# A change to a kernel

A Trainium2 kernel in Tile. Each change is traced through the code before it is run; then its result is given, and at the end why.

## The inputs

From the reference program:

~~~python
D_MODEL = 1024
BATCH = 1
SEQ = 1024
DEPTH = 1
RWKV_HEADS = 8
RWKV_HEAD_DIM = 64
RWKV_WIDTH = RWKV_HEADS * RWKV_HEAD_DIM
DECAY_LORA = 64
AAA_LORA = 64
GATE_LORA = 160
RWKV_SIZES = (RWKV_WIDTH, RWKV_WIDTH, RWKV_WIDTH, DECAY_LORA, AAA_LORA, GATE_LORA)
RWKV_COLS = sum(RWKV_SIZES)
RWKV_GN_EPS = 64e-5
LRU_WIDTH = 512
LRU_BLOCKS = 8
LRU_BLOCK_DIM = LRU_WIDTH // LRU_BLOCKS
CONV_WIDTH = 4
LRU_C = 8.0
ATTN_HEAD_DIM = 64
DILATION_PAIRS = ((128, 1), (512, 4), (2048, 16))
N_GROUPS = len(DILATION_PAIRS)
HEADS_PER_GROUP = 4
ATTN_HEADS = N_GROUPS * HEADS_PER_GROUP
ATTN_WIDTH = ATTN_HEADS * ATTN_HEAD_DIM
ATTN_OUT_WIDTH = HEADS_PER_GROUP * ATTN_HEAD_DIM
BLK = 128
N_BUCKETS = 32
MAX_DISTANCE = 2048
NEG_INF = -1e30
N_BRANCHES = 3
D_FF = 4 * D_MODEL
RMS_EPS = 1e-6
IN_SIZES = (RWKV_COLS, LRU_WIDTH, LRU_WIDTH, ATTN_WIDTH, ATTN_WIDTH, ATTN_WIDTH, N_BRANCHES * D_MODEL)
D_IN = sum(IN_SIZES)
kernel_name = 'hybrid_rwkv7_rglru_dilated_attn_block'
~~~

The reference program's inputs, by name, type and shape:

~~~text
x: float32 [1, 1024, 1024]
rel_bias: float32 [32, 12]
norm_mix_g: float32 [1, 1024]
w_in: float32 [1, 1024, 8224]
rwkv_mu: float32 [1, 1824]
rwkv_w0: float32 [1, 512]
rwkv_w_up: float32 [1, 64, 512]
rwkv_a0: float32 [1, 512]
rwkv_a_up: float32 [1, 64, 512]
rwkv_g_up: float32 [1, 160, 512]
rwkv_k_k: float32 [1, 512]
rwkv_k_a: float32 [1, 512]
rwkv_r_k: float32 [1, 8, 64]
rwkv_ln_g: float32 [1, 512]
rwkv_ln_b: float32 [1, 512]
proj_a: float32 [1, 512, 1024]
conv_w: float32 [1, 4, 512]
conv_b: float32 [1, 512]
lru_wa: float32 [1, 8, 64, 64]
lru_ba: float32 [1, 512]
lru_wx: float32 [1, 8, 64, 64]
lru_bx: float32 [1, 512]
lru_lambda: float32 [1, 512]
proj_b: float32 [1, 512, 1024]
q_norm_g: float32 [1, 64]
k_norm_g: float32 [1, 64]
proj_c: float32 [1, 256, 1024]
w_out: float32 [1, 1024, 1024]
norm_mlp_g: float32 [1, 1024]
mlp_up: float32 [1, 1024, 4096]
mlp_down: float32 [1, 4096, 1024]
~~~

## The kernel

This version passes the check below. Parts that the changes do not touch are left out, as marked.

~~~python
import math
from contextlib import ExitStack, nullcontext
import numpy as np
import concourse.bass as bass
import concourse.tile as tile
from concourse import mybir
from concourse._compat import with_exitstack
F32 = mybir.dt.float32
F32R = mybir.dt.float32r
AF = mybir.ActivationFunctionType
ALU = mybir.AluOpType
AX = mybir.AxisListType
PSUM = bass.MemoryType.PSUM
DRAM = bass.MemoryType.DRAM
P = 128
T = 1024
D = 1024
KT = D // P
H = 512
DFF = 4096
RW = 512
LW = 512
KAPPA = math.exp(-0.5)
GN_EPS = 64e-5
RMS_EPS = 1e-6
NEG = -1e30
C_R, C_K, C_V, C_W, C_G = 0, 512, 1024, 1536, 1664
C_BX, C_BY, C_Q, C_KK, C_VV, C_Z = 1824, 2336, 2848, 3616, 4384, 5152
DILS = (1, 4, 8)
C_R_COLS = 320
N_BUCKETS = 32
MAX_DISTANCE = 2048
EW = 384
def _bucket(d):
    me = N_BUCKETS // 2
    d = np.maximum(d, 0)
    large = me + (
        np.log(np.maximum(d, 1).astype(np.float32) / np.float32(me))
        / np.float32(math.log(MAX_DISTANCE / me))
        * np.float32(N_BUCKETS - me)
    ).astype(np.int32)
    large = np.minimum(large, N_BUCKETS - 1)
    return np.where(d < me, d, large)
# ... lines 44 to 47 left out
    ones_blk = (p // 64 == q // 64).astype(np.float32)
    headsel = (p // 64 == np.arange(2)[None, :]).astype(np.float32)
    g = np.concatenate([eye, ones_blk, headsel], 1)
    pt, qt = p % 64, q % 64
    m_w = np.where(q < 64, pt < qt, pt <= qt).astype(np.float32)
# ... lines 53 to 55 left out
    m_b = ((pt // 16) == (qc // 16)).astype(np.float32)
# ... lines 57 to 63 left out
        bk = _bucket(np.maximum(rel, 0) * dil)
# ... lines 65 to 68 left out
PAR_ROWS = {}
# ... lines 70 to 82 left out
N_PAR_A, N_PAR = _par_layout()
def inv_sqrt(nc, dst, src, scale, eps, v, y, t):
    V = nc.vector
    V.tensor_scalar(v, src, scale, eps, ALU.mult, ALU.add)
    nc.scalar.activation(y, v, AF.Sqrt)
    V.reciprocal(y, y)
    V.tensor_tensor(t, y, y, ALU.mult)
    V.tensor_tensor(t, t, v, ALU.mult)
    V.tensor_scalar(t, t, -0.5, 1.5, ALU.mult, ALU.add)
    V.tensor_tensor(dst, y, t, ALU.mult)
def spread(S, dst, src):
    for h in range(2):
        s = src(h)
        n = dst.shape[1]
        S.dma_start(dst[64 * h : 64 * h + 64, :], bass.AP(tensor=s.tensor, offset=s.offset, ap=[[0, 64], [1, n]]))
@with_exitstack
def hybrid_block(ctx, tc, io, out, dbg=None):
    nc = tc.nc
    V, A, G, S, PE = nc.vector, nc.scalar, nc.gpsimd, nc.sync, nc.tensor
    dbg = dbg or {}
    cp = ctx.enter_context(tc.tile_pool(name="cp", bufs=1))
    wp = ctx.enter_context(tc.tile_pool(name="wp", bufs=1))
    dr = ctx.enter_context(tc.tile_pool(name="dr", bufs=1, space=DRAM))
    pg = ctx.enter_context(tc.tile_pool(name="pg", bufs=2, space=PSUM))
    pw = ctx.enter_context(tc.tile_pool(name="pw", bufs=1, space=PSUM))
    def psum(tag, bufs, name):
        return pw.tile([P, 512], F32, tag=tag, name=name, bufs=bufs)
    ya_d = dr.tile([RW, T], F32, name="ya_d")
    yb_d = dr.tile([LW, T], F32, name="yb_d")
    yc_d = dr.tile([P, T], F32, name="yc_d")
    eb_d = dr.tile([3, 12, EW], F32, name="eb_d")
    bias_d = dr.tile([3, 4, P, EW], F32, name="bias_d")
    ss_d = dr.tile([3, 8, T], F32, name="ss_d")
    rk_d = dr.tile([3, 64, P], F32, name="rk_d")
    cw_d = dr.tile([2, 3, 16, P], F32, name="cw_d")
    v_d = dr.tile([3, 8, P, 256], F32, name="v_d")
    qk_d = dr.tile([3, 2, 2, P, T], F32, name="qk_d")
    io = dict(io)
    io["st_d"] = dr.tile([3, 2, 32, P], F32, name="st_d")
    io["mg_d"] = [dr.tile([KT, P, T], F32, name=f"mg{b}_d") for b in range(2)]
    n_w, w3 = [0], []
    w3p = tc.tile_pool(name="w3", bufs=1, side="right")
    w3.append(w3p.__enter__())
    hpool = tc.tile_pool(name="hT", bufs=1)
    hp = hpool.__enter__()
    hh_t = hp.tile([P, KT, T], F32R, name="hh")
    hl_t = hp.tile([P, KT, T], F32R, name="hl")
    n1 = tc.tile_pool(name="n1", bufs=2)
# ... lines 131 to 133 left out
    def load_x(i):
        xts.append(np1.tile([P, D], F32, tag="xt", name=f"xt{i}", bufs=KT))
        S.dma_start(xts[i], x2d[i * P : (i + 1) * P, :])
    load_x(0)
    cg = cp.tile([P, 258], F32, name="cg")
# ... lines 139 to 141 left out
    ident, ones_blk, headsel = cg[:, 0:128], cg[:, 128:256], cg[:, 256:258]
    par = cp.tile([P, N_PAR], F32, name="par")
    der = cp.tile([P, 64], F32, name="der")
    sst = cp.tile([P, 3, 2, 2, 2, 8], F32, name="sst")
# ... lines 146 to 148 left out
    def load_pars(name, n0, n1, srcs, engine):
        stg = np1.tile([n1 - n0, P], F32, name=f"stg_{name}")
        V.memset(stg, 0.0)
        for key, off, ap in srcs:
            r0 = PAR_ROWS[key] - n0
            engine.dma_start(stg[r0 : r0 + ap.shape[0], off : off + ap.shape[1]], ap)
        def finish():
            pps = pg.tile([P, 512], F32, tag="g", name=f"pps_{name}")
            PE.transpose(pps[:, : n1 - n0], stg, ident[: n1 - n0, : n1 - n0])
            V.tensor_copy(par[:, n0:n1], pps[:, : n1 - n0])
        return finish
    mu = io["rwkv_mu"]
    load_pars("n", 0, 8, [("ng", 0, rows(io["norm_mix_g"]))], A)()
    lru_pars = load_pars("a", 8, N_PAR_A, [(k, 0, rows(io[n])) for k, n in (
        ("cb", "conv_b"), ("ba", "lru_ba"), ("bx", "lru_bx"), ("lam", "lru_lambda"))]
        + [("cw", 0, io["conv_w"].rearrange("o j (r c) -> (o j r) c", c=P))], G)
    def pc(key, i=0, n=P):
        return par[0:n, PAR_ROWS[key] + i : PAR_ROWS[key] + i + 1]
    def prange(key, n):
        return par[:, PAR_ROWS[key] : PAR_ROWS[key] + n]
    def omu(i, n=P):
        return der[0:n, i : i + 1]
    def tiny_rsqrt(pool, dst, src, scale, eps, shape, nm, bufs=2):
        tmp = [pool.tile(shape, F32, tag=f"rs_{t}", name=f"rs{t}_{nm}", bufs=bufs) for t in "vyt"]
        inv_sqrt(nc, dst, src, scale, eps, *tmp)
    def load_w(src, shape, nm):
        raw = wp.tile(shape, F32, tag="wraw", name=f"wr_{nm}", bufs=2)
        S.dma_start(raw, src)
        n_w[0] += 1
        pool, bufs = (w3[-1], 1) if w3 and n_w[0] % 3 == 0 else (wp, 2)
        hi = pool.tile(shape, F32R, tag="whi", name=f"wh_{nm}", bufs=bufs)
        lo = pool.tile(shape, F32R, tag="wlo", name=f"wl_{nm}", bufs=bufs)
        A.copy(hi, raw)
        G.tensor_tensor(lo, raw, hi, ALU.subtract)
        return hi, lo
    def mm3(ps, pairs, first=True, last=True):
        n = len(pairs)
        for i, (lh, ll, rh, rl) in enumerate(pairs):
            PE.matmul(ps, lh, rh, start=first and i == 0, stop=False)
            PE.matmul(ps, lh, rl, start=False, stop=False)
            PE.matmul(ps, ll, rh, start=False, stop=last and i == n - 1)
    def load_cols(w2d, c0, n, nm):
        return load_w(w2d[:, c0 : c0 + n].rearrange("(k p) c -> p k c", p=P), [P, KT, n], nm)
    def gemm_pieces(w2d, c0, n, hh, hl, nm, evac, w=None):
        hi, lo = w or load_cols(w2d, c0, n, nm)
        for hf in range(2):
            ps = pg.tile([P, 512], F32, tag="g", name=f"g_{nm}_{hf}")
            mm3(ps[:n, :], [(hi[:, k, :], lo[:, k, :], hh[hf][:, k, :], hl[hf][:, k, :]) for k in range(KT)])
            evac(ps, hf)
            yield
    def norm_tile(pool, xt, nm, bufs=2):
        xn = pool.tile([P, D], F32, tag="nxn", name=f"xn_{nm}", bufs=bufs)
        ss = pool.tile([P, 1], F32, tag="nss", name=f"ss_{nm}", bufs=2)
        rs = pool.tile([P, 1], F32, tag="nrs", name=f"rs_{nm}", bufs=2)
        A.activation(xn, xt, AF.Square, accum_out=ss)
        tiny_rsqrt(pool, rs, ss, 1.0 / D, RMS_EPS, [P, 1], nm)
        V.tensor_scalar(xn, xt, rs, None, ALU.mult)
        return xn
    def norm_split(xns, gkey, hh, hl, ks, nm):
        for k in ks:
            ps = psum("w", 2, f"nt_{nm}{k}")
            for i in range(4):
                PE.transpose(ps[:, i * P : (i + 1) * P], xns[i][:, k * P : (k + 1) * P], ident)
            gcol = pc(gkey, k)
            last = A.activation(hh[:, k, :], ps, AF.Copy, scale=gcol)
            V.scalar_tensor_tensor(hl[:, k, :], ps, gcol, hh[:, k, :], ALU.mult, ALU.subtract)
        return last
# ... lines 216 to 219 left out
    def norm_half(hf):
        xns = [norm_tile(np1, xts[i], f"m{i}", 4) for i in range(4 * hf, 4 * hf + 4)]
        return norm_split(xns, "ng", hh[hf], hl[hf], range(KT), f"m{hf}")
# ... lines 223 to 226 left out
    def late_pars():
        load_pars("b", N_PAR_A, N_PAR, [("mur", 0, rows(mu[:, 0:1664])), ("mug", 0, mu[:, 1664:1824].rearrange("o (r c) -> (o r) c", c=80))]
            + [(k, 0, rows(io[n])) for k, n in (
                ("w0", "rwkv_w0"), ("a0", "rwkv_a0"), ("kk", "rwkv_k_k"), ("ka", "rwkv_k_a"), ("lng", "rwkv_ln_g"), ("lnb", "rwkv_ln_b"), ("mg", "norm_mlp_g"))]
            + [("rk", 0, io["rwkv_r_k"].rearrange("o (r h) c -> (o r) (h c)", h=2))]
            + [(k, o, io[n]) for k, n in (("qg", "q_norm_g"), ("kg", "k_norm_g")) for o in (0, 64)], S)()
        V.tensor_scalar(der[:, 0:15], prange("mur", 15), -1.0, 1.0, ALU.mult, ALU.add)
        V.tensor_scalar(der[:, 15:19], prange("kk", 4), -1.0, None, ALU.mult)
        V.tensor_scalar(der[:, 19:23], prange("ka", 4), -1.0, 1.0, ALU.mult, ALU.add)
        V.scalar_tensor_tensor(der[:, 23:24], pc("qg"), 0.125, pc("kg"), ALU.mult, ALU.mult)
        for j, key in enumerate(("w0", "a0", "ka", "kk")):
            V.tensor_scalar(der[:, 24 + 4 * j : 28 + 4 * j], prange(key, 4), 0.5, None, ALU.mult)
# ... lines 239 to 252 left out
    with tc.tile_pool(name="vp", bufs=1) as vp:
# ... lines 254 to 261 left out
    def load_pc(m):
        raw = wp.tile([P, 2, 256], F32, tag="wraw", name=f"p2r{m}", bufs=2)
        S.dma_start(raw, io["proj_c"][0][:, m * P : (m + 2) * P].rearrange("(k p) c -> p k c", p=P))
        wh = gt.tile([P, 2, 256], F32R, tag="pwh", name=f"p2h{m}", bufs=1)
        wl = gt.tile([P, 2, 256], F32R, tag="pwl", name=f"p2l{m}", bufs=1)
        A.copy(wh, raw)
        G.tensor_tensor(wl, raw, wh, ALU.subtract)
        return wh, wl
    w3.append(ctx.enter_context(tc.tile_pool(name="w4", bufs=1, side="right")))
    gt_p = tc.tile_pool(name="gt", bufs=1)
    gt = gt_p.__enter__()
    gy = gt
    gy_p = tc.tile_pool(name="gy", bufs=1)
    gy2 = gy_p.__enter__()
    zs = gate_c_z(tc, pieces, gt, ths)
    def fills():
        yield from gate_ab(tc, io, pieces, pg, gt, gy2, wp, ya_d, yb_d, load_w, mm3)
        for cc in range(2):
            yc.append([gt.tile([P, T], F32R, tag=t, name=f"{t}2{cc}", bufs=2) for t in ("yh", "yl")])
        raw = wp.tile([P, T], F32, tag="wraw", name="yr2", bufs=2)
        S.dma_start(raw, yc_d)
        A.copy(yc[0][0], raw)
        V.tensor_tensor(yc[0][1], raw, yc[0][0], ALU.subtract)
        pws.append(load_pc(0))
        for _ in range(4):
            next(zs)
            yield
# ... lines 289 to 298 left out
    mp = tc.tile_pool(name="mh", bufs=1, side="right")
    mhp = mp.__enter__()
    mhi, mlo = ([[mhp.tile([P, H], F32R, name=f"{nm}{k}{hf}") for hf in range(2)] for k in range(KT)] for nm in ("mhi", "mlo"))
# ... lines 302 to 305 left out
def attn_values(tc, io, hh, hl, load_w, mm3, pg, wp, v_d):
    nc = tc.nc
    A, S = nc.scalar, nc.sync
    w_in = io["w_in"][0]
    for g, dil in enumerate(DILS):
# ... lines 311 to 313 left out
        for s in range(8):
# ... lines 315 to 320 left out
            ps = pg.tile([P, 512], F32, tag="g", name=f"v{g}{s}")
            mm3(ps[:, 0:256], [(sel(hh, k), sel(hl, k), wv[k // 4][0][:, k % 4, :], wv[k // 4][1][:, k % 4, :]) for k in range(KT)])
            vo = wp.tile([P, H], F32, tag="vo", name=f"vo{g}{s}", bufs=4)
# ... lines 324 to 326 left out
def attn_qk(tc, pieces, wp, pg, qk_d, cg, sst, ss_d, rk_d):
    nc = tc.nc
    V = nc.vector
    ident = cg[:, 0:128]
    hsel = wp.tile([P, 2], F32R, name="hsel")
    nc.gpsimd.tensor_copy(hsel, cg[:, 256:258])
    for g in range(3):
        for cc in range(2):
            for x, c0 in ((0, C_Q), (1, C_KK)):
                def ev(ps, hf, g=g, cc=cc, x=x):
                    dil = DILS[g]
                    n = H // dil
                    zo = wp.tile([P, dil, n], F32, tag="vo", name=f"zo{g}{cc}{x}{hf}", bufs=4)
                    nc.scalar.copy(zo.rearrange("p r i -> p i r"), ps.rearrange("p (i r) -> p i r", r=dil))
                    nc.sync.dma_start(qk_d[g, x, cc].rearrange("p (r i) -> p r i", r=dil)[:, :, hf * n : hf * n + n], zo)
                    sqh = wp.tile([P, H], F32R, tag="vo", name=f"zqh{g}{cc}{x}{hf}", bufs=4)
                    sql = wp.tile([P, H], F32R, tag="vo", name=f"zql{g}{cc}{x}{hf}", bufs=4)
                    sq = wp.tile([P, H], F32, tag="vo", name=f"zsq{g}{cc}{x}{hf}", bufs=4)
# ... lines 345 to 348 left out
                    ps = pg.tile([P, 512], F32, tag="g", name=f"zss{g}{cc}{x}{hf}")
# ... lines 350 to 355 left out
        tmp = wp.tile([64, 4, P], F32, tag="vo", name=f"rq{g}", bufs=4)
# ... lines 357 to 360 left out
        ps = pg.tile([P, 512], F32, tag="g", name=f"rkt{g}")
        nc.tensor.transpose(ps[:, 0:64], r, ident[0:64, 0:64])
        V.tensor_copy(sst[:, g, :, :, :, :].rearrange("p c x h s -> p (c x h s)"), ps[:, 0:64])
def rwkv(tc, io, dbg, gemm, pieces, psum, pc, omu, der, cg, ya_d, tiny_rsqrt, values, qks):
    nc = tc.nc
    V, A, G, S, PE = nc.vector, nc.scalar, nc.gpsimd, nc.sync, nc.tensor
    ident, ones_blk, headsel = cg[:, 0:128], cg[:, 128:256], cg[:, 256:258]
    half = [slice(0, 64), slice(64, 128)]
    with tc.tile_pool(name="rc", bufs=1) as rc, tc.tile_pool(name="rf", bufs=2) as rf, tc.tile_pool(
        name="ru", bufs=2
    ) as ru, tc.tile_pool(name="rt", bufs=2) as rt, tc.tile_pool(name="rd", bufs=2, space=DRAM) as rd:
        cr = rc.tile([P, C_R_COLS], F32, name="cr")
        S.dma_start(cr, io["c_r"])
        m_w = cr[:, 0:128]
        m_ab = cr[:, 0:64]
        i64 = cr[:, 128:192]
        m_q = cr[:, 192:256]
        m_b = cr[:, 256:320]
        rst = rc.tile([P, 256], F32, name="rst")
        V.memset(rst, 1.0)
        V.memset(rst[:, 0::64], 0.0)
        wau = rc.tile([P, RW], F32, name="wau")
        S.dma_start(wau[0:64, :], io["rwkv_w_up"][0])
        S.dma_start(wau[64:128, :], io["rwkv_a_up"][0])
        gu = rc.tile([80, 2, RW], F32, name="gu")
        S.dma_start(gu, io["rwkv_g_up"][0].rearrange("(j p) c -> p j c", p=80))
        uvts = [rc.tile([P, 2, 2, 2, 64], F32, name=f"uvt{b}") for b in range(2)]
        x32ts = [rc.tile([P, 2, P], F32, name=f"x32t{b}") for b in range(2)]
        ltos = [rc.tile([P, 2, P], F32, name=f"lto{b}") for b in range(2)]
        for t in (*uvts, *x32ts, *ltos):
            G.memset(t, 0.0)
        zl = rc.tile([P, 16], F32, name="zl")
        def shift_evac(dst, mui, mucol, n, zi):
            def ev(ps, hf):
                f = dst(hf)
                A.activation(f, ps[:n, :], AF.Copy, scale=omu(mui, n))
                V.scalar_tensor_tensor(f[:, 1:H], ps[:n, 0 : H - 1], mucol, f[:, 1:H], ALU.mult, ALU.add)
                if hf == 0:
                    V.tensor_copy(zl[:n, zi : zi + 1], ps[:n, H - 1 : H])
                else:
                    V.scalar_tensor_tensor(f[:, 0:1], zl[:n, zi : zi + 1], mucol, f[:, 0:1], ALU.mult, ALU.add)
            return ev
        wa = rc.tile([P, T], F32, name="wa")
        xg = rc.tile([80, 2, T], F32, name="xg")
        def lora():
            gemm(C_W, P, "xwa", shift_evac(lambda hf: wa[:, hf * H : hf * H + H], 12, pc("muw"), P, 12))
            for j in range(2):
                gemm(C_G + 80 * j, 80, f"xg{j}",
                     shift_evac(lambda hf, j=j: xg[:, j, hf * H : hf * H + H], 13 + j, pc("mug", j, 80), 80, 13 + j))
            for hf in range(2):
                sl = slice(hf * H, hf * H + H)
                A.activation(wa[0:64, sl], wa[0:64, sl], AF.Tanh)
                A.activation(xg[:, :, sl], xg[:, :, sl], AF.Sigmoid)
        fs, pins, dpins = {}, [], []
        def stream(nm, p):
            c0, mi = {"k": (C_K, 4), "r": (C_R, 0), "v": (C_V, 8)}[nm]
            def dst(hf):
                f = rf.tile([P, H], F32, tag=f"f{nm}", name=f"f{nm}{p}{hf}", bufs=4 if nm == "v" else 2)
                fs[(nm, p, hf)] = f
                return f
            return pieces(c0 + P * p, P, f"{nm}{p}", shift_evac(dst, mi + p, pc("mu" + nm, p), P, mi + p))
        units = {}
        v4 = lambda t: t.rearrange("p (i t) -> p i t", t=P)
        v44 = lambda t: t.rearrange("p (i c t) -> p i c t", c=2, t=64)
        def phase_a(n):
# ... lines 426 to 430 left out
            t512 = lambda tag, bufs=1: ru.tile([P, H], F32, tag=tag, name=f"{tag}_{u}", bufs=bufs)
# ... lines 432 to 444 left out
            for i in range(4):
                for c in range(2):
                    PE.matmul(ps[half[1 - c], 2 * i : 2 * i + 2], sq[:, i * P + 64 * c : i * P + 64 * c + 64], headsel, start=True, stop=True)
            rn2 = ru.tile([P, 4, 2], F32, tag="rn2", name=f"rn2_{u}")
            V.tensor_scalar(rn2.rearrange("p i h -> p (i h)"), ps[:, 0:8], 1e-24, None, ALU.max)
            V.reciprocal(rn2, rn2)
# ... lines 451 to 458 left out
            wc = ru.tile([P, 8], F32, tag="wc", name=f"wc_{u}")
            V.tensor_copy(wc, en.rearrange("p (c t) -> p c t", t=64)[:, :, 63])
            ar = ru.tile([P, 4, 4, 64], F32, tag="ar", name=f"ar_{u}")
            bk = ru.tile([P, 4, 4, 64], F32, tag="bk", name=f"bk_{u}")
            for c in range(2):
                V.scalar_tensor_tensor(ar[:, :, 1 - c, :], v44(fk)[:, :, c, :], der[:, 15 + p : 16 + p], v44(ecx)[:, :, c, :], ALU.mult, ALU.mult)
            V.tensor_tensor(ec, fk, ec, ALU.mult)
            V.scalar_tensor_tensor(bk[:, :, 1:3, :], v44(ec), der[:, 36 + p : 37 + p], v44(aa), ALU.mult, ALU.mult)
            lt = ru.tile([P, 2, 4, 64], F32, tag="lt", name=f"lt_{u}")
            for h in range(2):
                hs = half[h]
                pm = psum("w", 2, f"m_{u}{h}")
                for i in range(4):
                    for c in range(2):
                        PE.matmul(pm[half[1 - c], 64 * i : 64 * i + 64], bk[hs, i, 1 + c, :], ar[hs, i, 1 - c, :], start=True, stop=True)
                for i in range(4):
                    V.scalar_tensor_tensor(lt[:, h, i, :], pm[:, 64 * i : 64 * i + 64], rn2[:, i, h : h + 1], m_ab, ALU.mult, ALU.mult)
            x16t = ru.tile([P, 8, 64], F32, tag="x16t", name=f"x16t_{u}")
            G.tensor_tensor(x16t, lt.rearrange("p h i t -> p (h i) t"), m_b.unsqueeze(1).to_broadcast([P, 8, 64]), ALU.mult)
            lc = ru.tile([P, 8, 16], F32, tag="lc", name=f"lc_{u}", bufs=1)
            V.tensor_reduce(lc, x16t.rearrange("p m (b t) -> p m t b", t=16), AX.X, ALU.add)
            ltd = rd.tile([8, 8, 16, 16], F32, tag="ltd", name=f"ltd_{u}")
            S.dma_start(ltd.rearrange("m b s t -> (b s) m t"), lc)
            gs = ru.tile([64, 16, 16], F32, tag="gs", name=f"gs_{u}", bufs=1)
            S.dma_start(gs.rearrange("p s t -> p (s t)"), ltd.rearrange("m b s t -> (m b) (s t)"))
            gx = ru.tile([64, 16, 16], F32, tag="gx", name=f"gx_{u}", bufs=1)
            gt = ru.tile([64, 64], F32, tag="gt", name=f"gt_{u}", bufs=1)
# ... lines 486 to 493 left out
            gxd = rd.tile([8, 8, 16, 16], F32, tag="gxd", name=f"gxd_{u}")
            S.dma_start(gxd.rearrange("m b s t -> (m b) (s t)"), gx.rearrange("p s t -> p (s t)"))
            xc = ru.tile([P, 8, 16], F32, tag="lc", name=f"xc_{u}", bufs=1)
            S.dma_start(xc, gxd.rearrange("m b s t -> (b s) m t"))
            V.tensor_tensor(ar[:, :, 2:4, :], v44(fr), v44(en), ALU.mult)
            G.tensor_scalar(aa, aa, der[:, 32 + p : 33 + p], der[:, 19 + p : 20 + p], ALU.mult, ALU.add)
            V.tensor_tensor(bk[:, :, 0::3, :], v44(ec), v44(aa), ALU.mult)
            units[n] = dict(rn2=rn2, wc=wc, ar=ar, bk=bk, lt=lt, x16t=x16t, xc=xc, x16=ru.tile([P, 8, 64], F32, tag="x16", name=f"x16_{u}"), fv=fv,
                            ysb=ru.tile([P, 4, 2, 64], F32, tag="ysb", name=f"ysb_{u}"),
                            st=ru.tile([P, 4, 2, 6], F32, tag="st", name=f"st_{u}", bufs=1),
                            mv=ru.tile([P, 4, 2, 2], F32, tag="mv", name=f"mv_{u}", bufs=1))
        def phase_a2(n):
            d = units[n]
            x16t, xc, x16 = d["x16t"], d["xc"], d["x16"]
            with tc.issue_after(dpins[-1].ins) if dpins else nullcontext():
                V.tensor_tensor(x16t.rearrange("p m (b t) -> p m b t", t=16), xc.unsqueeze(2).to_broadcast([P, 8, 4, 16]),
                                m_b.rearrange("p (b t) -> p b t", t=16).unsqueeze(1).to_broadcast([P, 8, 4, 16]), ALU.mult)
                V.transpose(x16.rearrange("p m t -> p (m t)"), x16t.rearrange("p m t -> p (m t)"))
        def phase_b(n, i, state):
            d = units[n]
            ar, bk, rn2, wc, lt, x16, x16t = (d[k] for k in ("ar", "bk", "rn2", "wc", "lt", "x16", "x16t"))
            w = f"{n}{i}"
# ... lines 516 to 522 left out
            rz = rt.tile([P, 2, 2, 64], F32, tag="rz", name=f"rz_{w}")
            A.copy(rz[:, :, 1, :], v2(pt[:, 0:128]))
            bkt = rt.tile([P, 2, P], F32, tag="bkt", name=f"bkt_{w}")
            A.copy(bkt.rearrange("p c j -> p (c j)"), pt[:, 128:384])
            uvt = uvts[(4 * n + i) % 2]
            for c in range(2):
                V.tensor_copy(uvt[half[c], :, c, 0, :], v2(pt[half[c], 384:512]))
            ws = rt.tile([P, 2, 2, P], F32, tag="ws", name=f"ws_{w}")
            for h in range(2):
                hs = half[h]
                pw_ = psum("w", 2, f"wm_{w}{h}")
                for c in range(2):
                    PE.matmul(pw_[:, c * P : (c + 1) * P], bk[hs, i, 2 * c : 2 * c + 2, :].rearrange("p x t -> p (x t)"),
                              ar[hs, i, 1:3, :] if c == 0 else ar[hs, i, 0::3, :], start=True, stop=True)
                V.tensor_tensor(ws[:, h, :, :], v2(pw_[:, 0:256]), m_w.unsqueeze(1).to_broadcast([P, 2, P]), ALU.mult)
            lto = ltos[(4 * n + i) % 2]
            for q in range(2):
                G.tensor_scalar(lto[64 * q : 64 * q + 32, :, 64 * q + 32 : 64 * q + 64], lt[64 * q : 64 * q + 32, :, i, 32:64],
                                1.0, 1.0, ALU.mult, ALU.mult)
            pq = psum("s", 2, f"q_{w}")
            for h in range(2):
                for q in range(2):
                    PE.matmul(pq[half[q], 64 * h : 64 * h + 64], lt[half[q], h, i, :], x16[half[q], 4 * h + i, :], start=True, stop=True)
            qq = rt.tile([P, 2, 64], F32, tag="qq", name=f"qq_{w}", bufs=1)
            V.tensor_tensor(qq, v2(pq[:, 0:128]), m_q.unsqueeze(1).to_broadcast([P, 2, 64]), ALU.mult)
            px = psum("s", 2, f"x_{w}")
            for h in range(2):
                for q in range(2):
                    PE.matmul(px[half[q], 64 * h : 64 * h + 64], qq[half[q], h, :], x16t[half[q], 4 * h + i, :], start=True, stop=True)
            x32t = x32ts[(4 * n + i) % 2]
            for q in range(2):
                V.tensor_tensor(x32t[half[q], :, half[q]], v2(px[half[q], 0:128]), x16t[half[q], i::4, :], ALU.add)
# ... lines 555 to 563 left out
            z1 = rt.tile([P, 2, 2, 64], F32, tag="z1", name=f"z1_{w}", bufs=1)
# ... lines 565 to 572 left out
            for h in range(2):
                for c in range(2):
                    r = half[1 - c]
                    o = uvt[r, h, c, :, :].rearrange("p x d -> p (x d)")
                    if c == 0:
                        A.activation(o, pz[r, P * h : P * h + P], AF.Copy, scale=rn2[r, i, h : h + 1])
                    else:
                        V.tensor_scalar(o, pz[r, P * h : P * h + P], rn2[r, i, h : h + 1], None, ALU.mult)
# ... lines 581 to 586 left out
            rs = rt.tile([P, 2, P], F32, tag="rs", name=f"rs_{w}", bufs=1)
            dpins.append(V.tensor_tensor(v2(rs[:, 1, :]), v2(pb[1][:, 256:384]), i64.unsqueeze(1).to_broadcast([P, 2, 64]), ALU.add))
            V.tensor_tensor(rs[:, 0, :], pb[0][:, 256:384], ar[:, i, 2:4, :].rearrange("p c t -> p (c t)"), ALU.add)
            for c in range(2):
# ... lines 591 to 596 left out
                ns = rt.tile([P, 64], F32, tag="state", name=f"s_{w}{c}", bufs=3)
# ... lines 598 to 610 left out
        def phase_c(n):
            d = units.pop(n)
            p, hf = n // 2, n % 2
            u = f"{p}{hf}"
            sl = slice(hf * H, hf * H + H)
            cs = slice(p * P, (p + 1) * P)
            ysb, mv = d["ysb"], d["mv"]
            rk = ru.tile([P, H], F32, tag="sq", name=f"rk_{u}", bufs=1)
            for c in range(2):
                V.scalar_tensor_tensor(v44(rk)[:, :, c, :], d["ar"][:, :, 2 + c, :], pc("rk", p), d["bk"][:, :, 3 * c, :], ALU.mult, ALU.mult)
            ps = psum("w", 2, f"bo_{u}")
            PE.matmul(ps, ones_blk, rk, start=True, stop=True)
            ya = ru.tile([P, H], F32, tag="ec", name=f"ya_{u}", bufs=1)
            V.tensor_tensor(ya, ps, d["fv"], ALU.mult)
            rstd = ru.tile([P, 8], F32, tag="rstd", name=f"rstd_{u}", bufs=1)
            tiny_rsqrt(ru, rstd, mv.rearrange("p i h s -> p (i h) s")[:, :, 1], 1.0, GN_EPS, [P, 8], f"gn{u}")
            pt = psum("w", 2, f"yt_{u}")
            for i in range(4):
                for h in range(2):
                    V.tensor_scalar(ysb[:, i, h, :], ysb[:, i, h, :], mv[:, i, h, 0:1], rstd[:, 2 * i + h : 2 * i + h + 1],
                                    ALU.subtract, ALU.mult)
                PE.transpose(pt[:, i * P : (i + 1) * P], ysb[:, i, :, :].rearrange("p h d -> p (h d)"), ident)
            V.scalar_tensor_tensor(ya, pt, pc("lng", p), ya, ALU.mult, ALU.add)
            ps = psum("w", 2, f"g_{u}")
            for j in range(2):
                PE.matmul(ps, gu[:, j, cs], xg[:, j, sl], start=j == 0, stop=j == 1)
            V.scalar_tensor_tensor(ya, ya, pc("lnb", p), ps, ALU.add, ALU.mult)
            S.dma_start(ya_d[cs, sl], ya)
        def streams(p):
            for nm in "krv":
                yield from stream(nm, p)
        def take(it, n):
            for _ in range(n):
                next(it, None)
# ... lines 645 to 647 left out
        phase_a2(0)
        st = None
        for n in range(8):
# ... lines 651 to 654 left out
            for i in range(4):
                st = phase_b(n, i, st)
                if i == 0 and n < 7:
                    phase_a(n + 1)
                if i == 1 and n > 0:
                    phase_c(n - 1)
                if i == 1 and n < 7:
# ... lines 662 to 671 left out
        phase_c(7)
# ... lines 673 to 677 left out
def lru(tc, io, dbg, pieces, psum, pc, der, yb_d, second_half, w0, lru_pars):
    nc = tc.nc
    V, A, G, S, PE = nc.vector, nc.scalar, nc.gpsimd, nc.sync, nc.tensor
    with tc.tile_pool(name="lc", bufs=1) as lc, tc.tile_pool(name="lu", bufs=2) as lu:
        zxs, gels, its = {}, {}, {}
        def start(c, x):
            if x == 0:
                zx = zxs[c] = lu.tile([P, T + 3], F32, tag="zx", name=f"zx{c}", bufs=2)
                V.memset(zx[:, 0:3], 0.0)
                its[(c, 0)] = pieces(C_BX + P * c, P, f"bx{c}", lambda ps, hf: A.copy(zx[:, 3 + hf * H : 3 + hf * H + H], ps), w0.get((c, 0)))
            else:
                gel = gels[c] = lu.tile([P, T], F32, tag="gel", name=f"gel{c}", bufs=2)
                its[(c, 1)] = pieces(C_BY + P * c, P, f"by{c}",
                                     lambda ps, hf: A.activation(gel[:, hf * H : hf * H + H], ps, AF.Gelu_apprx_tanh), w0.get((c, 1)))
# ... lines 692 to 697 left out
        for key in ("wa", "wx"):
            w = lc.tile([P, 4, P], F32, name=f"lru_{key}")
# ... lines 700 to 704 left out
        tl = lambda nm: lc.tile([P, 4], F32, name=f"lt_{nm}")
# ... lines 706 to 726 left out
        for c in range(4):
# ... lines 728 to 733 left out
            xc = lu.tile([P, T], F32, tag="xc", name=f"xc{c}", bufs=1)
# ... lines 735 to 738 left out
            for key, bk in (("wa", "ba"), ("wx", "bx")):
                gt[key] = lu.tile([P, T], F32, tag="g" + key, name=f"g{key}{c}", bufs=1)
# ... lines 741 to 745 left out
            th = lu.tile([P, T], F32, tag="th", name=f"th{c}", bufs=1)
            A.activation(th, gt["wa"], AF.Tanh, scale=spp[:, c : c + 1])
            aa = lu.tile([P, T], F32, tag="laa", name=f"laa{c}", bufs=1)
# ... lines 749 to 758 left out
            yb = lu.tile([P, T], F32, tag="yb", name=f"yb{c}", bufs=1)
# ... lines 760 to 763 left out
def attention(tc, io, dbg, psum, der, cg, yc_d, yc, bias_d, sst, rk_d, cw_d, v_d, qk_d, fill):
    nc = tc.nc
    V, A, G, S, PE = nc.vector, nc.scalar, nc.gpsimd, nc.sync, nc.tensor
    ident, headsel = cg[:, 0:128], cg[:, 256:258]
    gcol = der[:, 23:24]
    with tc.tile_pool(name="ac", bufs=1) as ac, tc.tile_pool(name="au", bufs=2) as au:
        zt, rqks, vts, biases, stats, ogs, pins = {}, {}, {}, {}, {}, {}, []
        def load(cc, g):
            for x in range(2):
                z = zt[(cc, g, x)] = au.tile([P, T], F32, tag=f"z{x}", name=f"z{x}_{g}{cc}", bufs=2)
                S.dma_start(z, qk_d[g, x, cc])
        def prep(cc, g):
            u = f"{g}{cc}"
            bias = biases[(cc, g)] = au.tile([P, 2, 256], F32, tag="bias", name=f"bias{u}", bufs=2)
# ... lines 778 to 781 left out
            for hf in range(2):
                rb = au.tile([P, H], F32, tag="bc", name=f"rb{u}{hf}")
# ... lines 784 to 786 left out
            stats[(cc, g)] = au.tile([P, 2, 2, 8], F32, tag="stat", name=f"stat{u}", bufs=4)
        def tiles(cc, g, sp, po):
# ... lines 789 to 793 left out
            for h in range(2):
                hs = slice(64 * h, 64 * h + 64)
                pl = psum("s", 2, f"l{u}{sp}{h}")
                lg = au.tile([P, 2, 256], F32, tag="lg", name=f"lg{u}{sp}{h}")
                nm = au.tile([P, 2], F32, tag="nm", name=f"nm{u}{sp}{h}")
# ... lines 799 to 815 left out
                ptS = au.tile([P, 2, 2, P], F32, tag="ptS", name=f"ptS{u}{sp}{h}")
# ... lines 817 to 834 left out
        def combine_rows(cc, g):
# ... lines 836 to 838 left out
            st32 = au.tile([32, P], F32, tag="st32", name=f"st32{g}{cc}", bufs=1)
            V.tensor_copy(st32, ps[0:32, 0:P])
            S.dma_start(io["st_d"][g, cc], st32)
            for x in range(2):
                t = rows[(cc, g, x)] = ac.tile([16, P], F32, tag=f"row{g}{x}", name=f"row{g}{x}{cc}")
# ... lines 844 to 847 left out
        def combine(cc):
            E = V if cc else G
# ... lines 850 to 852 left out
            small = lambda nm: ac.tile([16, P], F32, tag=nm, name=f"{nm}{cc}")
# ... lines 854 to 871 left out
            for hf in range(2):
                sl = slice(hf * H, hf * H + H)
                y = ac.tile([P, H], F32, tag="y", name=f"yc{cc}{hf}")
                for g, dil in enumerate(DILS):
                    cb = au.tile([P, H], F32, tag="bc", name=f"cb{cc}{hf}{g}")
# ... lines 877 to 879 left out
                    else:
                        t = au.tile([P, H], F32, tag="lg", name=f"yt{cc}{hf}{g}")
# ... lines 882 to 891 left out
        units = [(cc, g) for cc in range(2) for g in range(3)]
        owed = 0.0
        def filler(n, lag=6):
            nonlocal owed
            owed += n
            while owed >= 1:
                owed -= 1
                with tc.issue_after(pins[-lag].ins) if len(pins) >= lag else nullcontext():
                    next(fill, None)
# ... lines 901 to 904 left out
        for n, (cc, g) in enumerate(units):
            ogs[(cc, g)] = ac.tile([P, T], F32, tag=f"og{g}", name=f"og{g}{cc}", bufs=2 if g == 0 else 1)
            vt = vts[(cc, g)] = au.tile([P, 8, P], F32, tag="vt", name=f"vt{g}{cc}", bufs=1)
# ... lines 908 to 922 left out
def bias_tiles(tc, io, psum, eb_d, bias_d):
    nc = tc.nc
    V, S, PE = nc.vector, nc.sync, nc.tensor
    with tc.tile_pool(name="eb", bufs=1) as ab:
        ce = ab.tile([33, 3 * EW], F32, name="ce")
        S.dma_start(ce, io["c_e"])
        rb = ab.tile([33, 12], F32, name="rb")
        nc.gpsimd.memset(rb, 1.0)
        S.dma_start(rb[0:32, :], io["rel_bias"])
        eb = ab.tile([12, 3, EW], F32, name="eb")
# ... lines 933 to 940 left out
def gate_ab(tc, io, pieces, pg, gt, gy2, wp, ya_d, yb_d, load_w, mm3):
    nc = tc.nc
    V, A, G, S = nc.vector, nc.scalar, nc.gpsimd, nc.sync
    steps = [(b, m) for b in (1, 0) for m in range(KT)]
    ys, wts, ths = {}, {}, {}
    def z_steps(b, m):
        def ev(ps, hf):
            th = ths[(b, m, hf)] = gt.tile([P, H], F32, tag="th", name=f"th{b}{m}{hf}", bufs=4)
            A.activation(th, ps, AF.Tanh, scale=0.5)
        yield from pieces(C_Z + b * D + m * P, P, f"zg{b}{m}", ev)
    def load_y(b):
        for k in range(4):
            raw = wp.tile([P, T], F32, tag="wraw", name=f"yr{b}{k}", bufs=2)
            S.dma_start(raw, (yb_d if b else ya_d)[k * P : (k + 1) * P, :])
            pool = gt if k < 2 else gy2
            h = pool.tile([P, T], F32R, tag="yh", name=f"yh{b}{k}", bufs=2)
            l = pool.tile([P, T], F32R, tag="yl", name=f"yl{b}{k}", bufs=2)
            A.copy(h, raw)
            (G if k % 2 else V).tensor_tensor(l, raw, h, ALU.subtract)
            ys[(b, k)] = (h, l)
    def proj_steps(b, m):
# ... lines 962 to 968 left out
        for hf in range(2):
            sl = slice(hf * H, hf * H + H)
            th = ths.pop((b, m, hf))
            if b == 0:
                tb = gt.tile([P, H], F32, tag="tb", name=f"tb{m}{hf}", bufs=2)
                S.dma_start(tb, io["mg_d"][0][m, :, sl])
            ps = pg.tile([P, 512], F32, tag="g", name=f"pj{b}{m}{hf}")
# ... lines 976 to 986 left out
def gate_c_z(tc, pieces, gt, ths):
    for m in range(KT):
        def ev(ps, hf):
            th = ths[(m, hf)] = gt.tile([P, H], F32, tag="th", name=f"th2{m}{hf}", bufs=4)
            tc.nc.scalar.activation(th, ps, AF.Tanh, scale=0.5)
        yield from pieces(C_Z + 2 * D + m * P, P, f"zg2{m}", ev)
def gates_c(tc, io, psum, gt, zs, ths, mhi, mlo, yc, load_pc, pw, mm3):
    nc = tc.nc
    V, A, G, S = nc.vector, nc.scalar, nc.gpsimd, nc.sync
    for m in range(KT):
# ... lines 997 to 999 left out
        for hf in range(2):
            sl = slice(hf * H, hf * H + H)
            th = ths.pop((m, hf))
            tb = gt.tile([P, H], F32, tag="tb", name=f"tb2{m}{hf}", bufs=2)
# ... lines 1004 to 1012 left out
def tail(tc, io, last, dbg, psum, pg, mh_pool, mhi, mlo, load_w, mm3, gemm_pieces, norm_tile, norm_split, out):
    nc = tc.nc
    V, A, G, S = nc.vector, nc.scalar, nc.gpsimd, nc.sync
    x2d, outd = io["x"][0], out[0]
    with tc.tile_pool(name="x2", bufs=1) as xp:
        x2 = xp.tile([P, 8, D], F32, name="x2")
# ... lines 1019 to 1021 left out
        hh, hl = ([xp.tile([P, KT, H], F32R, name=f"{nm}0")] for nm in ("hh2", "hl2"))
        n2 = tc.tile_pool(name="n2", bufs=2)
        np2 = n2.__enter__()
        xns = {}
        for n in range(4):
# ... lines 1027 to 1029 left out
            for i in range(8):
                ps = psum("s", 2, f"wo{n}{i}") if i % 2 else pg.tile([P, 512], F32, tag="g", name=f"wo{n}{i}")
# ... lines 1032 to 1042 left out
        with tc.tile_pool(name="h2", bufs=1, side="right") as h2:
            hh.append(h2.tile([P, KT, H], F32R, name="hh21"))
            hl.append(h2.tile([P, KT, H], F32R, name="hl21"))
            def second_half():
                norm_split([xns[q] for q in range(4, 8)], "mg", hh[1], hl[1], range(KT), "f1")
                n2.__exit__(None, None, None)
            second_half()
            with tc.tile_pool(name="wd", bufs=1) as wd, tc.tile_pool(name="mu", bufs=2) as mu:
                us = {}
                def up(f):
                    uh = mu.tile([P, T], F32R, tag="uh", name=f"uh{f}", bufs=4)
                    ul = mu.tile([P, T], F32R, tag="ul", name=f"ul{f}", bufs=4)
                    def ev(ps, hf):
                        sl = slice(hf * H, hf * H + H)
                        r = mu.tile([P, H], F32, tag="r", name=f"r{f}{hf}")
                        A.activation(r, ps, AF.Relu)
                        A.activation(uh[:, sl], r, AF.Square)
                        V.tensor_tensor(r, r, r, ALU.mult)
                        G.tensor_tensor(ul[:, sl], r, uh[:, sl], ALU.subtract)
                    [None for _ in gemm_pieces(io["mlp_up"][0], f * P, P, hh, hl, f"up{f}", ev)]
                    us[f] = (uh, ul)
                def down(c):
                    ws = []
                    for f in (2 * c, 2 * c + 1):
                        raw = wd.tile([P, D], F32, tag="draw", name=f"dr{f}", bufs=2)
                        S.dma_start(raw, io["mlp_down"][0][f * P : (f + 1) * P, :])
                        h = wd.tile([P, D], F32R, tag="dhi", name=f"dh{f}", bufs=4)
                        l = wd.tile([P, D], F32R, tag="dlo", name=f"dl{f}", bufs=4)
# ... lines 1071 to 1089 left out
_INS = ['x', 'rel_bias', 'norm_mix_g', 'w_in', 'rwkv_mu', 'rwkv_w0', 'rwkv_w_up', 'rwkv_a0', 'rwkv_a_up', 'rwkv_g_up',
# ... lines 1091 to 1093 left out
def kernel(**inputs):
# ... lines 1095 to 1100 left out
    for name, a in given.items():
        arrays[f"in_{name}_dram"] = a
        io[name] = nc.dram_tensor(f"in_{name}_dram", a.shape, mybir.dt.from_np(a.dtype), kind="ExternalInput").ap()
    out = nc.dram_tensor("out_0_dram", (1, T, D), F32, kind="ExternalOutput").ap()
# ... lines 1105 to 1109 left out
~~~

## The check

Each version is built for the chip and then run in the instruction-level simulator with its race detector on. The run must end, and the outputs must be finite and agree with the reference within bounds. A version can fail by a data race, a semaphore race, a deadlock, NaN or inf, wrong values, a read of memory that it has not written, or a refusal by the build. The simulator fills memory that was never written with NaN and refuses most reads of bytes that still belong to an earlier tile. Tile gives a tile its slot at its first write; tiles of one tag take their slots in the order in which the code first writes them, while other ready work may be reordered; a deadlock over slots is found when the kernel is built.

## Change 1, to the kernel above

~~~diff
--- before.py
+++ after.py
@@ -372,7 +372,6 @@
         cr = rc.tile([P, C_R_COLS], F32, name="cr")
         S.dma_start(cr, io["c_r"])
         m_w = cr[:, 0:128]
-        m_ab = cr[:, 0:64]
         i64 = cr[:, 128:192]
         m_q = cr[:, 192:256]
         m_b = cr[:, 256:320]
@@ -442,12 +441,9 @@
             sq = t512("sq")
             A.activation(sq, fk, AF.Square, scale=pc("kk", p))
             ps = psum("w", 2, f"ss_{u}")
-            for i in range(4):
-                for c in range(2):
-                    PE.matmul(ps[half[1 - c], 2 * i : 2 * i + 2], sq[:, i * P + 64 * c : i * P + 64 * c + 64], headsel, start=True, stop=True)
-            rn2 = ru.tile([P, 4, 2], F32, tag="rn2", name=f"rn2_{u}")
-            V.tensor_scalar(rn2.rearrange("p i h -> p (i h)"), ps[:, 0:8], 1e-24, None, ALU.max)
-            V.reciprocal(rn2, rn2)
+            PE.matmul(ps, ones_blk, sq, start=True, stop=True)
+            V.tensor_scalar(sq, ps, 1e-24, None, ALU.max)
+            V.reciprocal(sq, sq)
             cum = t512("cum")
             for q in range(2):
                 V.tensor_tensor_scan(cum[:, q * 256 : q * 256 + 256], rst, sig[:, q * 256 : q * 256 + 256], 0.0, ALU.mult, ALU.add)
@@ -463,18 +459,37 @@
             for c in range(2):
                 V.scalar_tensor_tensor(ar[:, :, 1 - c, :], v44(fk)[:, :, c, :], der[:, 15 + p : 16 + p], v44(ecx)[:, :, c, :], ALU.mult, ALU.mult)
             V.tensor_tensor(ec, fk, ec, ALU.mult)
-            V.scalar_tensor_tensor(bk[:, :, 1:3, :], v44(ec), der[:, 36 + p : 37 + p], v44(aa), ALU.mult, ALU.mult)
-            lt = ru.tile([P, 2, 4, 64], F32, tag="lt", name=f"lt_{u}")
-            for h in range(2):
-                hs = half[h]
-                pm = psum("w", 2, f"m_{u}{h}")
-                for i in range(4):
+            G.tensor_tensor(sq, sq, aa, ALU.mult)
+            V.scalar_tensor_tensor(bk[:, :, 1:3, :], v44(ec), der[:, 36 + p : 37 + p], v44(sq), ALU.mult, ALU.mult)
+            G.tensor_scalar(aa, aa, der[:, 32 + p : 33 + p], der[:, 19 + p : 20 + p], ALU.mult, ALU.add)
+            V.tensor_tensor(bk[:, :, 0::3, :], v44(ec), v44(aa), ALU.mult)
+            V.tensor_tensor(ar[:, :, 2:4, :], v44(fr), v44(en), ALU.mult)
+            units[n] = dict(wc=wc, ar=ar, bk=bk, fv=fv, x16t=ru.tile([P, 8, 64], F32, tag="x16t", name=f"x16t_{u}"),
+                            x16=ru.tile([P, 8, 64], F32, tag="x16", name=f"x16_{u}"),
+                            ysb=ru.tile([P, 4, 2, 64], F32, tag="ysb", name=f"ysb_{u}"),
+                            st=ru.tile([P, 4, 2, 6], F32, tag="st", name=f"st_{u}", bufs=1),
+                            mv=ru.tile([P, 4, 2, 2], F32, tag="mv", name=f"mv_{u}", bufs=1))
+        def products(n, j):
+            d = units[n]
+            ar, bk = d["ar"], d["bk"]
+            ws = d[("ws", j)] = ru.tile([P, 2, 2, 2, P], F32, tag="ws", name=f"ws_{n}{j}", bufs=3)
+            for q in range(2):
+                i = 2 * j + q
+                for h in range(2):
+                    hs = half[h]
+                    pw_ = psum("w", 2, f"wm_{n}{i}{h}")
                     for c in range(2):
-                        PE.matmul(pm[half[1 - c], 64 * i : 64 * i + 64], bk[hs, i, 1 + c, :], ar[hs, i, 1 - c, :], start=True, stop=True)
-                for i in range(4):
-                    V.scalar_tensor_tensor(lt[:, h, i, :], pm[:, 64 * i : 64 * i + 64], rn2[:, i, h : h + 1], m_ab, ALU.mult, ALU.mult)
-            x16t = ru.tile([P, 8, 64], F32, tag="x16t", name=f"x16t_{u}")
-            G.tensor_tensor(x16t, lt.rearrange("p h i t -> p (h i) t"), m_b.unsqueeze(1).to_broadcast([P, 8, 64]), ALU.mult)
+                        PE.matmul(pw_[:, c * P : (c + 1) * P], bk[hs, i, 2 * c : 2 * c + 2, :].rearrange("p x t -> p (x t)"),
+                                  ar[hs, i, 1:3, :] if c == 0 else ar[hs, i, 0::3, :], start=True, stop=True)
+                    V.tensor_tensor(ws[:, q, h, :, :], pw_[:, 0:256].rearrange("p (c t) -> p c t", c=2), m_w.unsqueeze(1).to_broadcast([P, 2, P]), ALU.mult)
+            for c in range(2):
+                r = half[1 - c]
+                G.tensor_tensor(d["x16t"][r, 4 * j : 4 * j + 4, :], ws[r, :, :, c, 0:64].rearrange("p q h t -> p (q h) t"),
+                                m_b[r].unsqueeze(1).to_broadcast([64, 4, 64]), ALU.mult)
+        def phase_a1(n):
+            d = units[n]
+            x16t = d["x16t"]
+            u = f"{n // 2}{n % 2}"
             lc = ru.tile([P, 8, 16], F32, tag="lc", name=f"lc_{u}", bufs=1)
             V.tensor_reduce(lc, x16t.rearrange("p m (b t) -> p m t b", t=16), AX.X, ALU.add)
             ltd = rd.tile([8, 8, 16, 16], F32, tag="ltd", name=f"ltd_{u}")
@@ -495,13 +510,7 @@
             S.dma_start(gxd.rearrange("m b s t -> (m b) (s t)"), gx.rearrange("p s t -> p (s t)"))
             xc = ru.tile([P, 8, 16], F32, tag="lc", name=f"xc_{u}", bufs=1)
             S.dma_start(xc, gxd.rearrange("m b s t -> (b s) m t"))
-            V.tensor_tensor(ar[:, :, 2:4, :], v44(fr), v44(en), ALU.mult)
-            G.tensor_scalar(aa, aa, der[:, 32 + p : 33 + p], der[:, 19 + p : 20 + p], ALU.mult, ALU.add)
-            V.tensor_tensor(bk[:, :, 0::3, :], v44(ec), v44(aa), ALU.mult)
-            units[n] = dict(rn2=rn2, wc=wc, ar=ar, bk=bk, lt=lt, x16t=x16t, xc=xc, x16=ru.tile([P, 8, 64], F32, tag="x16", name=f"x16_{u}"), fv=fv,
-                            ysb=ru.tile([P, 4, 2, 64], F32, tag="ysb", name=f"ysb_{u}"),
-                            st=ru.tile([P, 4, 2, 6], F32, tag="st", name=f"st_{u}", bufs=1),
-                            mv=ru.tile([P, 4, 2, 2], F32, tag="mv", name=f"mv_{u}", bufs=1))
+            d["xc"] = xc
         def phase_a2(n):
             d = units[n]
             x16t, xc, x16 = d["x16t"], d["xc"], d["x16"]
@@ -511,7 +520,8 @@
                 V.transpose(x16.rearrange("p m t -> p (m t)"), x16t.rearrange("p m t -> p (m t)"))
         def phase_b(n, i, state):
             d = units[n]
-            ar, bk, rn2, wc, lt, x16, x16t = (d[k] for k in ("ar", "bk", "rn2", "wc", "lt", "x16", "x16t"))
+            ar, bk, wc, x16, x16t = (d[k] for k in ("ar", "bk", "wc", "x16", "x16t"))
+            ws = d[("ws", i // 2)][:, i % 2, :, :, :]
             w = f"{n}{i}"
             ti = slice(i * P, (i + 1) * P)
             v2 = lambda ap: ap.rearrange("p (h t) -> p h t", h=2)
@@ -527,31 +537,23 @@
             uvt = uvts[(4 * n + i) % 2]
             for c in range(2):
                 V.tensor_copy(uvt[half[c], :, c, 0, :], v2(pt[half[c], 384:512]))
-            ws = rt.tile([P, 2, 2, P], F32, tag="ws", name=f"ws_{w}")
-            for h in range(2):
-                hs = half[h]
-                pw_ = psum("w", 2, f"wm_{w}{h}")
-                for c in range(2):
-                    PE.matmul(pw_[:, c * P : (c + 1) * P], bk[hs, i, 2 * c : 2 * c + 2, :].rearrange("p x t -> p (x t)"),
-                              ar[hs, i, 1:3, :] if c == 0 else ar[hs, i, 0::3, :], start=True, stop=True)
-                V.tensor_tensor(ws[:, h, :, :], v2(pw_[:, 0:256]), m_w.unsqueeze(1).to_broadcast([P, 2, P]), ALU.mult)
             lto = ltos[(4 * n + i) % 2]
             for q in range(2):
-                G.tensor_scalar(lto[64 * q : 64 * q + 32, :, 64 * q + 32 : 64 * q + 64], lt[64 * q : 64 * q + 32, :, i, 32:64],
+                G.tensor_scalar(lto[64 * q : 64 * q + 32, :, 64 * q + 32 : 64 * q + 64], ws[64 * q : 64 * q + 32, :, 1 - q, 32:64],
                                 1.0, 1.0, ALU.mult, ALU.mult)
             pq = psum("s", 2, f"q_{w}")
             for h in range(2):
                 for q in range(2):
-                    PE.matmul(pq[half[q], 64 * h : 64 * h + 64], lt[half[q], h, i, :], x16[half[q], 4 * h + i, :], start=True, stop=True)
-            qq = rt.tile([P, 2, 64], F32, tag="qq", name=f"qq_{w}", bufs=1)
+                    PE.matmul(pq[half[q], 64 * h : 64 * h + 64], ws[half[q], h, 1 - q, 0:64], x16[half[q], 2 * i + h, :], start=True, stop=True)
+            qq = rt.tile([P, 2, 64], F32, tag="qq", name=f"qq_{w}")
             V.tensor_tensor(qq, v2(pq[:, 0:128]), m_q.unsqueeze(1).to_broadcast([P, 2, 64]), ALU.mult)
             px = psum("s", 2, f"x_{w}")
             for h in range(2):
                 for q in range(2):
-                    PE.matmul(px[half[q], 64 * h : 64 * h + 64], qq[half[q], h, :], x16t[half[q], 4 * h + i, :], start=True, stop=True)
+                    PE.matmul(px[half[q], 64 * h : 64 * h + 64], qq[half[q], h, :], x16t[half[q], 2 * i + h, :], start=True, stop=True)
             x32t = x32ts[(4 * n + i) % 2]
             for q in range(2):
-                V.tensor_tensor(x32t[half[q], :, half[q]], v2(px[half[q], 0:128]), x16t[half[q], i::4, :], ALU.add)
+                V.tensor_tensor(x32t[half[q], :, half[q]], v2(px[half[q], 0:128]), x16t[half[q], 2 * i : 2 * i + 2, :], ALU.add)
             pv = psum("s", 2, f"mv_{w}")
             for h in range(2):
                 for c in range(2):
@@ -561,7 +563,7 @@
             pz = psum("s", 2, f"z1_{w}")
             for h in range(2):
                 PE.matmul(pz[:, P * h : P * h + P], x32t[:, h, :], rz[:, h, :, :].rearrange("p x d -> p (x d)"), start=True, stop=True)
-            z1 = rt.tile([P, 2, 2, 64], F32, tag="z1", name=f"z1_{w}", bufs=1)
+            z1 = rt.tile([P, 2, 2, 64], F32, tag="z1", name=f"z1_{w}")
             A.copy(fl(z1), pz[:, 0:256])
             pe_ = psum("s", 2, f"e_{w}")
             for h in range(2):
@@ -570,21 +572,16 @@
             pz = psum("s", 2, f"z_{w}")
             for h in range(2):
                 PE.matmul(pz[:, P * h : P * h + P], x32t[:, h, :], rz[:, h, :, :].rearrange("p x d -> p (x d)"), start=True, stop=True)
-            for h in range(2):
-                for c in range(2):
-                    r = half[1 - c]
-                    o = uvt[r, h, c, :, :].rearrange("p x d -> p (x d)")
-                    if c == 0:
-                        A.activation(o, pz[r, P * h : P * h + P], AF.Copy, scale=rn2[r, i, h : h + 1])
-                    else:
-                        V.tensor_scalar(o, pz[r, P * h : P * h + P], rn2[r, i, h : h + 1], None, ALU.mult)
+            for c in range(2):
+                r = half[1 - c]
+                (V.tensor_copy if c else A.copy)(uvt[r, :, c, :, :].rearrange("p h x d -> p h (x d)"), v2(pz[r, 0:256]))
             pb = [psum(f"ac{h}", 1, f"ac_{w}{h}") for h in range(2)]
             for h in range(2):
                 for c in range(2):
                     o = slice(256 + 64 * c, 320 + 64 * c)
                     PE.matmul(pb[0][half[h], o], uvt[:, h, c, 1, :], ws[:, h, c, 64:128], start=True, stop=True)
                     PE.matmul(pb[1][half[h], o], uvt[:, h, c, 1, :], bkt[:, c, half[h]], start=True, stop=True)
-            rs = rt.tile([P, 2, P], F32, tag="rs", name=f"rs_{w}", bufs=1)
+            rs = rt.tile([P, 2, P], F32, tag="rs", name=f"rs_{w}")
             dpins.append(V.tensor_tensor(v2(rs[:, 1, :]), v2(pb[1][:, 256:384]), i64.unsqueeze(1).to_broadcast([P, 2, 64]), ALU.add))
             V.tensor_tensor(rs[:, 0, :], pb[0][:, 256:384], ar[:, i, 2:4, :].rearrange("p c t -> p (c t)"), ALU.add)
             for c in range(2):
@@ -645,6 +642,9 @@
         lora()
         take(streams(0), 7)
         phase_a(0)
+        products(0, 0)
+        products(0, 1)
+        phase_a1(0)
         phase_a2(0)
         st = None
         for n in range(8):
@@ -656,9 +656,13 @@
                 st = phase_b(n, i, st)
                 if i == 0 and n < 7:
                     phase_a(n + 1)
+                    products(n + 1, 0)
+                if i == 1 and n < 7:
+                    products(n + 1, 1)
+                    phase_a1(n + 1)
                 if i == 1 and n > 0:
                     phase_c(n - 1)
-                if i == 1 and n < 7:
+                if i == 2 and n < 7:
                     phase_a2(n + 1)
                 if n % 2 == 0 and p < 3:
                     take(nxt, (2, 1, 2, 2)[i])
~~~

### Trace

1. The hunks in order:
   - The `m_ab` view is dropped.
   - The norm becomes one matmul `ones_blk` x `sq` into a "w" bank. `rn2` goes, and `sq` is overwritten with 1/max(.).
   - `sq` is multiplied by `aa` on G and read by the write of `bk[:, :, 1:3, :]`. The other halves of `bk` and `ar` move up. `lt` and its matmuls go, and `units[n]` is filled in `phase_a`.
   - New `products(n, j)` has tag "ws" in `ru` with `bufs=3`, "w" banks, and writes `x16t`.
   - New `phase_a1` holds the DMA round trip; `d["xc"]` is set there.
   - `phase_b` reads `ws` for `lt`, uses indices `2*i+h`, gives `qq`, `z1` and `rs` two slots, and copies `pz` unscaled.
   - The call order is new: `products(n+1, 0)` after i=0; `products(n+1, 1)` and `phase_a1` after i=1, before `phase_c(n-1)`; `phase_a2` after i=2.

2. Is the new matmul legal? `ps` is [128, 512] fp32, 2048 bytes, so exactly one bank, which meets the Trainium skill's PSUM limit of one bank per matmul output. `start=True` begins the group. Row p receives the sum over its own 64-row head, so `sq[p, t]` is 1/max(ss, 1e-24) for that head and token. V reads PSUM once and writes SBUF. `G.tensor_tensor(sq, sq, aa, ALU.mult)` has SBUF operands only. Legal.

3. Does `ws` hold what `lt` held? For c=0 the stationary operand is `bk` slots 0,1 and the moving operand is `ar` slots 1,2. Rows 64:128, columns 0:64 are therefore bk1 by ar1, as in the old `pm[half[1]]`. For c=1 the operands are slots 2,3 and 0,3, so rows 0:64, columns 0:64 are bk2 by ar0, as in the old `pm[half[0]]`. Row half q therefore belongs to c = 1-q, which is what `ws[half[q], h, 1 - q, 0:64]` and the `lto` line use. `m_ab` was columns 0:64 of `m_w`, so the mask is unchanged.

4. Is the factor applied once? The old code scaled `lt` rows and the final `uvt` rows. Now `bk` slots 1,2 carry it, so `ws` and `bkt` carry it and `uvt` is copied plain. Slots 0 and 3, used by `phase_c`, come from `aa` and `ec` without `sq`. G rewrites `aa` after the product into `sq`, and `bk` slots 1,2 read `sq` rather than `aa`. The arithmetic agrees on the printed lines; some lines of `phase_b` are left out.

5. Do the `x16t` indices agree? Strides within `ws` are 512 for q and 256 for h, so (q h) merges with step 256. Block 4j+2q+h equals 2i+h. With j=1, q=1, h=0, i=3 the block is 6, and `phase_b` uses 6. Two j and two c fill all 8 blocks and both halves before `phase_a1` reads them. Names are set in time: `d["xc"]` before `phase_a2`, and `("ws", i // 2)` before `phase_b(n, i)`.

6. Can three "ws" slots suffice? At n=0, ws(0,0) and ws(0,1) take two. After `phase_b(0,0)`, ws(1,0) takes the third. ws(1,1) follows `phase_b(0,1)`, the last reader of ws(0,0). In a middle trip ws(n+1,1) likewise reuses the slot of ws(n,0). The last trip adds none. No cycle in this tag.

7. Do the longer lives of other tags close a cycle? `sq = t512("sq")` has `bufs=1`, and `phase_c` writes `rk` with `tag="sq"`, `bufs=1`, so they share one slot. The first writes in code order are sq(0), sq(1), then after `phase_b(1,0)` sq(2) by `phase_a(2)`, then after `phase_b(1,1)` rk(0) by `phase_c(0)`.

   `ar` and `bk` have the pool's two slots (`ru`, `bufs=2`). When `phase_a(2)` first writes bk(2), the two slots hold bk(0) and bk(1). bk(0) is still to be read by `phase_c(0)`: `d["bk"][:, :, 3 * c, :]` in the op that writes `rk`. ar(0) is read by the same op. So bk(2) and ar(2) wait for rk(0).

   Before the change, sq(2) was last read by the matmuls with `headsel`, which need neither `ar` nor `bk`. Its slot came free, rk(0) was written, bk(0) and ar(0) were released, and ar(2) and bk(2) could follow. Scheduling the ops of `phase_c(0)` that write `rk` ahead of that part of `phase_a(2)` was possible since other ready work may be reordered.

   After the change, the last reader of sq(2) is `V.scalar_tensor_tensor(bk[:, :, 1:3, :], v44(ec), der[:, 36 + p : 37 + p], v44(sq), ...)`, which is also the first write of bk(2).

8. Follow the waits at n=1:
   - sq(2) is released only after the first write of bk(2).
   - That write needs a "bk" slot. bk(1) has readers in `phase_b(1, 2)` and `phase_b(1, 3)`, which come later, and the slot in turn is that of bk(0).
   - bk(0) is released only after the two `rk(0)` ops.
   - rk(0) needs the single "sq" slot, held by sq(2).

   Could rk(0) be written before sq(2)? Tiles of one tag are first written in code order, and `phase_a(n + 1)` at i=0 precedes `phase_c(n - 1)` at i=1, so no. Could bk(2) use the slot of bk(1) instead? Releasing bk(1) needs `phase_c(1)`, whose rk(1) is also of tag "sq" and comes after rk(0). No exit either. For the first trip, n=0, `phase_a(1)` takes the second "bk" slot and no `phase_c` runs, so the cycle is met first with `phase_a(2)`.

9. Remaining places:
   - The "ec" tag, shared by `ya`: ec(2) is held until bk(2) is written, but `ya` comes after `rk` and `rk` does not need it, so alone it closes no cycle.
   - The unscaled `pz` copies read partition half r with out and in shapes [64, 2, 128], legal on V and A.
   - SBUF: "ws" takes 12 KiB in `ru` against 4 KiB in `rt` before, `lt` frees 4 KiB, and `qq`, `z1`, `rs` add about 2.5 KiB. The total cannot be formed from the printed lines.

10. Weighing: arithmetic, indices and masks agree. The one fault is the slot cycle sq(2) → bk(2) → bk(0) → rk(0) → sq(2). It rests on printed lines and holds on every schedule, since first-write order within a tag is fixed. The forecast is a deadlock over slots, found when the kernel is built. Lack of SBUF space is a weaker possibility.

Verdict before the run: it deadlocks (chance of passing: 4 in 100).

### Result

The version deadlocked.

~~~text
DeadlockException: Deadlock detected!
Tile rk_00_2723 (needed by I-2724, InstTensorScalarPtr from kernel.py::617) is waiting for a slot of tag 'sq' of pool 'ru' (bufs=1); all of that tag's slots are held by sq_10_2398.
Tile ar_10_2414 (needed by I-2416, InstTensorScalarPtr from kernel.py::460) is waiting for a slot of tag 'ar' of pool 'ru' (bufs=2); all of that tag's slots are held by ar_00_1536, ar_01_1745.
Tile bk_10_2415 (needed by I-2420, InstTensorScalarPtr from kernel.py::463) is waiting for a slot of tag 'bk' of pool 'ru' (bufs=2); all of that tag's slots are held by bk_00_1537, bk_01_1746.
Tile gx_11_3541 (needed by I-3543, InstMemset from kernel.py::501) is waiting for a slot of tag 'gx' of pool 'ru' (bufs=1); all of that tag's slots are held by gx_10_2685.
Tile fk20_3395 (needed by I-3396, InstActivation from kernel.py::395) is waiting for a slot of tag 'fk' of pool 'rf' (bufs=2); all of that tag's slots are held by fk10_1810, fk11_1839.
Tile g_r2_0_3622 (needed by I-3623, InstMatmult from kernel.py::187) is waiting for a slot of tag 'g' of pool 'pg' (bufs=2); all of that tag's slots are held by g_k2_0_3370, g_k2_1_3399.
Tile wh_wv10_4072 (needed by I-4074, InstTensorCopy from kernel.py::181) is waiting for a slot of tag 'whi' of pool 'wp' (bufs=2); all of that tag's slots are held by wh_r2_3618, wh_v2_3772.
Tile wr_z001_4584 (needed by I-4585, InstDMACopy from kernel.py::176) is waiting for a slot of tag 'wraw' of pool 'wp' (bufs=2); all of that tag's slots are held by wr_wv10_4070, wr_wv11_4076.
If the tiles on a line above must be live at the same time, raise bufs= for their tag or give some of them another tag.
  line 1109, in kernel: with tile.TileContext(nc, schedule_with_timeline_sim=True) as tc:
~~~

## Trying a fix

Steps 7 and 8 found it: rk_00 waits behind sq_10, while ar_10 and bk_10 wait for ar_00 and bk_00; the other lines follow. Calling phase_c(n - 1) before phase_a(n + 1) frees them first, without the space that another tag takes, and covers ya's "ec" too.

~~~diff
--- before.py
+++ after.py
@@ -655,4 +655,6 @@
             for i in range(4):
                 st = phase_b(n, i, st)
+                if i == 0 and n > 0:
+                    phase_c(n - 1)
                 if i == 0 and n < 7:
                     phase_a(n + 1)
@@ -661,6 +663,4 @@
                     products(n + 1, 1)
                     phase_a1(n + 1)
-                if i == 1 and n > 0:
-                    phase_c(n - 1)
                 if i == 2 and n < 7:
                     phase_a2(n + 1)
~~~

rk(0) now precedes sq(2) and needs only the slot of sq(1), whose readers finish before it in code order. bk(0) and ar(0) are then free before bk(2) and ar(2). The patch adds no bytes and keeps every phase_c call once. The larger "ws" may still exceed SBUF, and left-out lines of phase_b may hide another slot or value fault; both look less likely than a pass. Chance of passing: 82 in 100.

The patched version passed the check.

The run confirms that the cycle is gone and that the "ws" slots fit; the patched version was not run on a chip. It cures the fault. It moves all of `phase_c`. The two `rk` ops alone would not do: the matmul that reads `rk` frees the slot that sq(2) takes, and its "w" tile may not come after that of the matmul that reads sq(2). The "w" tiles of `phase_c` now come before the next unit's in first-write order. "the other lines follow" rests partly on left-out lines. No other printed place needs mending.

## Why change 1 failed

When all of a tag's slots are held, the release of at least one of them must not wait, directly or through other slots, for a later tile of that tag; here the tag has one slot. The rule comes from Tile's slots: they are given at first write, in code order within a tag. Before the change, the last printed readers of `sq` were the `headsel` matmuls, which need neither `ar` nor `bk`, so the slot came free for `rk` without either.

On a chip. The build stops while the instructions are being ordered, so no program exists and nothing reaches a chip.

The trace in hindsight. The forecast was right, and steps 7 and 8 decided it. Whether SBUF holds the tiles, which step 9 left open, is settled by the run: the patched version keeps the same tiles and passed.

To carry over. When a change makes a tile live until a write into another tag's slot, check whether that slot's release needs a later first write of the first tag that can only take the tile's own slot.
